# A change to a kernel

A Trainium2 kernel in Tile. Each change is traced through the code before it is run; then its result is given, and at the end why.

## The inputs

From the reference program:

~~~python
D_MODEL = 1024
BATCH = 1
SEQ = 256
DEPTH = 2
PLE_DIM = 256
MIX_WIDTH = 256
N_BRANCH = 4
S5_WIDTH = MIX_WIDTH
S5_GROUP = 16
S5_GROUPS = S5_WIDTH // S5_GROUP
S5_STATE = 64
MLA_HEADS = 4
MLA_NOPE = 64
MLA_ROPE = 32
MLA_V = 64
MLA_Q_LORA = 192
MLA_KV_LORA = 128
Q_BLOCK = 128
HG_HEADS = 4
HG_K = 64
HG_V = 64
HG_CHUNK = 16
RET_HEADS = 4
RET_K = 64
RET_V = 64
RET_CHUNK = 64
D_FF = 3584
N_EXPERTS = 8
TOP_K = 2
D_FF_EXPERT = 3584
MOE_BLOCK = 128
N_DENSE = (DEPTH + 1) // 2
N_MOE = DEPTH // 2
ROPE_BASE = 10000.0
EPS = 1e-5
NEG_INF = -1e30
ALPHA = (2 * DEPTH) ** 0.25
BETA = (8 * DEPTH) ** -0.25
IN_SPLITS = (S5_WIDTH, MLA_Q_LORA, MLA_KV_LORA, MLA_ROPE,
             HG_HEADS * HG_K, HG_HEADS * HG_K, HG_HEADS * HG_V, HG_HEADS * HG_V,
             RET_HEADS * RET_K, RET_HEADS * RET_K, RET_HEADS * RET_V, RET_HEADS * RET_V,
             N_BRANCH * D_MODEL)
D_IN = sum(IN_SPLITS)
kernel_name = 'hybrid_gated_s5_mla_hgrn2_retnet_deepnorm'
~~~

The reference program's inputs, by name, type and shape:

~~~text
x: float32 [1, 256, 1024]
p: float32 [2, 1, 256, 256]
positions: int32 [1, 256]
w_in: float32 [2, 1024, 6752]
s5_a_re: float32 [2, 16, 64]
s5_a_im: float32 [2, 16, 64]
s5_log_dt: float32 [2, 16]
s5_b_re: float32 [2, 16, 64, 16]
s5_b_im: float32 [2, 16, 64, 16]
s5_c_re: float32 [2, 16, 16, 64]
s5_c_im: float32 [2, 16, 16, 64]
s5_d: float32 [2, 256]
s5_w_glu: float32 [2, 256, 256]
mla_q_norm: float32 [2, 192]
mla_kv_norm: float32 [2, 128]
mla_w_uq: float32 [2, 192, 384]
mla_w_ukv: float32 [2, 128, 512]
hg_lb_raw: float32 [2, 256]
hg_norm: float32 [2, 256]
ret_gn_g: float32 [2, 256]
ret_gn_b: float32 [2, 256]
w_branch: float32 [2, 4, 256, 1024]
w_o: float32 [2, 1024, 1024]
ln1_g: float32 [2, 1024]
ln1_b: float32 [2, 1024]
ff_w_gate: float32 [1, 1024, 3584]
ff_w_up: float32 [1, 1024, 3584]
ff_w_down: float32 [1, 3584, 1024]
moe_router: float32 [1, 1024, 8]
moe_w_gate: float32 [1, 8, 1024, 3584]
moe_w_up: float32 [1, 8, 1024, 3584]
moe_w_down: float32 [1, 8, 3584, 1024]
ple_w_gate: float32 [2, 1024, 1024]
ple_w_proj: float32 [2, 256, 1024]
ln2_g: float32 [2, 1024]
ln2_b: float32 [2, 1024]
~~~

## The kernel

This version passes the check below. Parts that the changes do not touch are left out, as marked.

~~~python
import math
from contextlib import ExitStack
import numpy as np
import concourse.bass as bass
import concourse.tile as tile
from concourse import mybir
from concourse._compat import with_exitstack
F32 = mybir.dt.float32
F32R = mybir.dt.float32r
I32 = mybir.dt.int32
U8 = mybir.dt.uint8
U32 = mybir.dt.uint32
# ... lines 13 to 16 left out
P = 128
T = 256
NT = 2
D = 1024
KD = D // P
DEPTH = 2
DIN = 6752
FF = 3584
NE = 8
# ... lines 26 to 28 left out
C_E = 0
# ... lines 30 to 70 left out
def split_const(x, bits, n):
    out = []
    for _ in range(n - 1):
# ... lines 74 to 81 left out
def tile_trunk(ctx, tc, x, p, positions, w_in, s5_a_re, s5_a_im, s5_log_dt, s5_b_re, s5_b_im, s5_c_re, s5_c_im,
               s5_d, s5_w_glu, mla_q_norm, mla_kv_norm, mla_w_uq, mla_w_ukv, hg_lb_raw, hg_norm,
               ret_gn_g, ret_gn_b, w_branch, w_o, ln1_g, ln1_b, ff_w_gate, ff_w_up, ff_w_down,
               moe_router, moe_w_gate, moe_w_up, moe_w_down, ple_w_gate, ple_w_proj, ln2_g, ln2_b,
               cst_d, msk_d, out, dbg=None, stop=None):
    nc = tc.nc
    V, G_, S, PE = nc.vector, nc.gpsimd, nc.scalar, nc.tensor
# ... lines 89 to 91 left out
    wp = ctx.enter_context(tc.tile_pool(name="wp", bufs=1))
    act = ctx.enter_context(tc.tile_pool(name="act", bufs=1))
    sm = ctx.enter_context(tc.tile_pool(name="sm", bufs=4))
    drp = ctx.enter_context(tc.tile_pool(name="drp", bufs=1, space=bass.MemoryType.DRAM))
    ph = {}
# ... lines 97 to 100 left out
    def mm_bank(name):
        return ps.tile([P, 512], F32, tag="mm", bufs=4, name=name)
    def ax_bank(name):
        return ps.tile([P, 512], F32, tag="ax", bufs=4, name=name)
    def tmp(name, shape=None):
        return ph["tmp"].tile(shape or [P, 512], F32, tag="t2", bufs=ph["t2"], name=name)
    class Stream:
        def __init__(self):
# ... lines 109 to 115 stand in the diff
            self.blocks.append(src)
            for n, c in enumerate(cuts):
                self.pieces.append((key + (n,), b, c, n == len(cuts) - 1))
        def load(self, cuts=1):
            b = self.loaded
            if b < len(self.blocks):
                src = self.blocks[b]
                slot = self.free.pop(0)
                raw = slot[0].tile([P, src.shape[1], src.shape[2]], F32, tag=slot[1], bufs=slot[2], name="raw")
                n = src.shape[1] // cuts
                for c in range(cuts):
                    nc.sync.dma_start(raw[:, c * n:(c + 1) * n, :], src[:, c * n:(c + 1) * n, :])
                self.raws[b] = raw, slot
                self.loaded += 1
        def start(self, n=None, cuts=1):
            for _ in range(len(self.free) if n is None else n):
                self.load(cuts)
        def grow(self, slots):
# ... lines 134 to 140 stand in the diff
                src = self.raws[b][0][:, r, c]
# ... lines 142 to 152 stand in the diff
                self.parts[self.split] = (hi, lo)
                self.split += 1
                if last:
                    self.free.append(self.raws.pop(b)[1])
                    self.load()
        def take(self, *key, further=True):
            assert self.pieces[self.used][0][:-1] == key, (self.pieces[self.used], key)
            self.ahead(self.used + (len(self.pair) if further else 1))
            r = self.parts.pop(self.used)
            self.used += 1
            return r
        def next(self):
            self.ahead(self.used + len(self.pair))
    RAW_BUFS, HL_BUFS, MORE_BUFS = 3, 3, 11
    T2, Y_BUFS = 12, 2
    ws = Stream()
    ALL = slice(None)
    def halves(n, per):
        return [(slice(r, r + per), ALL) for r in range(0, n, per)]
    side = []
    def start_side(gen):
        side.append([gen, 0])
        return side[-1]
    def pump():
        for s_ in list(side):
            s_[1] -= 1
            if s_[1] <= 0:
                step_side(s_)
    def step_side(s_):
        try:
            s_[1] = next(s_[0]) or 1
        except StopIteration:
            side.remove(s_)
    def drain_side(s_, what=""):
        n = 0
        while s_ in side:
            step_side(s_)
            n += 1
        if n and dbg is not None:
            print("drained", what, n)
    def mm3(o, ah, al, bh, bl, start, stop):
        PE.matmul(o, ah, bh, start=start, stop=False)
        PE.matmul(o, ah, bl, start=False, stop=False)
        PE.matmul(o, al, bh, start=False, stop=stop)
    def rows(t, r0, k, c0, n, ld):
        return dr(t, r0 * ld + c0, [[ld, P], [ld * P, k], [1, n]])
    x_mid = drp.tile([T, D], F32, name="x_mid")
    x_rows = drp.tile([T, D], F32, name="x_rows")
# ... lines 201 to 204 left out
        for tt in range(NT):
# ... lines 206 to 214 left out
    ident = cst[:, C_E:C_E + P]
# ... lines 216 to 263 left out
    def setup(ready, pad):
# ... lines 265 to 282 left out
        for tt in range(NT):
# ... lines 284 to 302 left out
        S.activation(rcos, angr, AF.Sin, scale=0.5)
        S.activation(stab, thr, AF.Sin)
        S.activation(hh, thr, AF.Sin, scale=0.5)
# ... lines 306 to 319 left out
        V.tensor_scalar(ctab, hh, 1.0, None, op0=OP.add)
# ... lines 321 to 331 left out
        V.tensor_tensor(near, zc, z, op=OP.is_equal)
        V.copy_predicated(em, near, ser)
        yield 1
        nre, nim, den, t1, t2 = (small(n) for n in ("nre", "nim", "den", "t1", "t2"))
        V.tensor_scalar(mag, em, 1.0, None, op0=OP.add)
# ... lines 337 to 385 left out
    def s5_setup(i, s5, pad, bank, turn):
# ... lines 387 to 413 left out
        s5v = [ph["tmp"].tile([P, 8, 4, 32], F32, tag="t4", bufs=ph["t4"], name=n) for n in ("s5vr", "s5vi")]
        w = ph["tmp"].tile([P, 8, 4, 32], F32, tag="t4", bufs=ph["t4"], name="s5w")
# ... lines 416 to 443 left out
        for r in range(2):
            yield from turn()
            for h in range(2):
                tp = bank("vtp")
# ... lines 448 to 479 left out
        s5.update(q=s5q, vt=vt, toep=toep, dec=dec, c=rtc[:, gs, :], s=rts[:, gs, :], d=d_col(i))
    def split_out(hi, lo, src, scale=None):
        if scale is None:
            S.activation(hi, src, AF.Copy)
            V.tensor_sub(lo, src, hi.bitcast(F32))
        else:
            S.activation(hi, src, AF.Copy, scale=scale)
            V.scalar_tensor_tensor(lo, src, scale, hi.bitcast(F32), op0=OP.mult, op1=OP.subtract)
    def new_parts():
        return [act.tile([P, KD, T], F32R, tag=t, bufs=1, name=t) for t in ("xh", "xl")]
    def channel_parts(src, tt, hi, lo):
        tsl = slice(tt * P, tt * P + P)
        for h in range(2):
            tp = ax_bank("xtp")
# ... lines 494 to 507 left out
    def normalize(src, tt, mv, gb, dst=None, halves=(0, 1)):
# ... lines 509 to 518 left out
            t = [ph["more"][0].tile([P, 2, 512], F32, tag="ye", bufs=2, name="gb") for _ in range(2)]
# ... lines 520 to 524 left out
    def proj_tok(hi, lo, key, n, name, pieces=4, by_tile=False):
        banks = [mm_bank(name) for _ in range(NT)]
        def products(q, tt, w):
            tsl = slice(tt * P, tt * P + P)
            for r in range(2):
                kk = 2 * q + r
# ... lines 531 to 546 left out
    def proj_feat(hi, lo, key, nf, name):
        banks = [mm_bank(name) for _ in range(nf // 2)]
        per = 8 // nf
        for q in range(KD // per):
            wh, wl = ws.take(*key, q // 2)
            for r in range(per):
                kk = per * q + r
# ... lines 554 to 571 left out
    def s5_mixer(i, up, s5, res):
# ... lines 573 to 591 left out
        V.tensor_tensor_scan(wr, dec, za, 0.0, op0=OP.mult, op1=OP.add)
        yield 1
        V.tensor_tensor_scan(wi, dec, zc_, 0.0, op0=OP.mult, op1=OP.add)
# ... lines 595 to 617 left out
        V.tensor_scalar(y2, y2, 0.044715, 1.0, op0=OP.mult, op1=OP.add)
        V.tensor_mul(y2, y2, ya)
        S.activation(y2, y2, AF.Tanh, scale=math.sqrt(2.0 / math.pi))
        yield 1
        V.scalar_tensor_tensor(ya, y2, 1.0, ya, op0=OP.add, op1=OP.mult)
# ... lines 623 to 640 left out
        S.activation(sg, zps, AF.Tanh, scale=0.5)
# ... lines 642 to 644 left out
        hi, lo = y_parts("ya")
        split_out(hi.rearrange("p f t -> p (f t)"), lo.rearrange("p f t -> p (f t)"), sg, 0.5)
        res[0] = (hi, lo)
    def s5_input(ups):
        up = tmp("up", [P, 8, 64])
# ... lines 650 to 658 left out
    def tok_to_y(src, name, scale=None):
        tp = ax_bank(name)
# ... lines 661 to 663 left out
        hi, lo = y_parts(name)
# ... lines 665 to 667 left out
        t = ph["tmp"].tile([P, 256], F32, tag="rowb", bufs=3, name=name)
# ... lines 669 to 671 left out
        t = ph["tmp"].tile([P, 256], F32, tag="silu", bufs=2, name=name)
        S.activation(t, ps_ap, AF.Tanh, scale=0.5)
        o = ph["tmp"].tile([P, 256], F32, tag="gate", bufs=4, name=name + "g")
        V.scalar_tensor_tensor(o, t, 1.0, ps_ap, op0=OP.add, op1=OP.mult)
        return o
    def hgrn_in(i, qps, fps):
        own = act.tile([P, 4, 512], F32, tag="pr", bufs=1, name="hg")
# ... lines 679 to 682 left out
        S.activation(th_, qps, AF.Tanh, scale=0.5)
        over = tmp("over")
        V.scalar_tensor_tensor(over, fps, -1.0, xm, op0=OP.mult, op1=OP.subtract)
        V.scalar_tensor_tensor(q, th_, 1.0, qps, op0=OP.add, op1=OP.mult)
        S.activation(e, xm, AF.Exp)
        l1, l2 = tmp("l1"), tmp("l2")
        S.activation(l1, e, AF.Ln, bias=1.0)
# ... lines 690 to 712 left out
    def hgrn_mixer(i, q, k, pm, sm_, late, res):
# ... lines 714 to 718 left out
        bk = heads_scores(f2(k), f2(q), (T0, T1), (T0, T1), "hgd")
        for h in range(2):
            V.tensor_tensor(A[h], bk[h].rearrange("p (l t) -> p l t", l=4), idb, op=OP.mult)
        for j in range(8):
            m = 1 << j
            vw = lambda t: t.rearrange("p (n h m) -> p n h m", h=2, m=m)
            E, X = tmp("hgE"), tmp("hgX")
# ... lines 726 to 739 left out
            if j < 7:
                bk = heads_scores(f2(X), f2(X), (T0, T1), (T0, T1), "hgl")
# ... lines 742 to 744 left out
            else:
                bk = heads_scores(f2(X), f2(X), (T0,), (T1,), "hgo")
                off = [ph["tmp"].tile([P, 2, P], F32, tag="O%d" % h, bufs=1, name="hgO%d" % h) for h in range(2)]
# ... lines 748 to 759 left out
        for tt in range(NT):
# ... lines 761 to 768 left out
        for tt in range(NT):
# ... lines 770 to 787 left out
        V.tensor_tensor(vw(a), src, cos, op=OP.mult)
        V.tensor_tensor(vw(b), src, sin, op=OP.mult)
# ... lines 790 to 793 left out
        for tt in range(NT):
# ... lines 795 to 800 left out
    def ret_mixer(i, rs, late, res):
        yield 2
        rT = ph["tmp"].tile([P, 4, T], F32, tag="t4", bufs=ph["t4"], name="rT")
        for tt in range(NT):
            tp = ax_bank("rtp")
# ... lines 806 to 811 left out
        off = [ph["tmp"].tile([P, 2, P], F32, tag="O%d" % h, bufs=1, name="rO%d" % h) for h in range(2)]
        bk = heads_scores(kT, qT, (T0, T1), (T0, T1), "rs")
# ... lines 814 to 818 left out
        bk = heads_scores(kT, qT, (T0,), (T1,), "ro")
# ... lines 820 to 829 left out
        V.tensor_reduce(mu, o8, axis=AX.X, op=OP.add)
# ... lines 831 to 835 left out
        gbs = [ph["tmp"].tile([P, 256], F32, tag="gateb", bufs=2, name="rgbt") for _ in range(NT)]
        for tt in range(NT):
# ... lines 838 to 845 left out
        for tt in range(NT):
# ... lines 847 to 852 left out
    def mla_mixer(i, cn, res):
        t3 = lambda name, shape: ph["tmp"].tile(shape, F32, tag="t3", bufs=3, name=name)
# ... lines 855 to 861 left out
        for tt in range(NT):
# ... lines 863 to 867 left out
        kpe = ph["tmp"].tile([P, NT, 32], F32, tag="kpe", bufs=1, name="kpe")
        for tt in range(NT):
# ... lines 870 to 873 left out
        for tt in range(NT):
# ... lines 875 to 878 left out
        for tt in range(NT):
# ... lines 880 to 889 left out
        for tt in range(NT):
# ... lines 891 to 901 left out
        for tt in range(NT):
# ... lines 903 to 909 left out
        qT = ph["tmp"].tile([P, 4, T], F32, tag="t4", bufs=ph["t4"], name="mqT")
        kT = ph["tmp"].tile([P, 4, T], F32, tag="t4", bufs=ph["t4"], name="mkT")
        for src, dst in ((qs, qT), (ks, kT)):
            for tt in range(NT):
                tp = ax_bank("mtp")
# ... lines 915 to 921 left out
        units = [(0, (0, 1, 2, 3)), (1, (0, 1)), (1, (2, 3))]
        scs = []
        for tt, hs in units:
            n = (tt + 1) * P
            sp = ax_bank("msc")
            for c, h in enumerate(hs):
# ... lines 928 to 935 left out
            for c, h in enumerate(hs):
# ... lines 937 to 939 left out
        for (tt, hs), sc in zip(units, scs):
            wt = tmp("mwt")
            tp = ax_bank("mwp")
            for c in range(4):
                PE.transpose(tp[:, c * P:(c + 1) * P], sc[:, c * P:(c + 1) * P], ident)
            S.copy(wt, tp)
            yield 1
            o = ax_bank("mo")
            for c, h in enumerate(hs):
# ... lines 949 to 958 left out
        yield from y_turn(1)
# ... lines 960 to 963 left out
    def plan_ffn(add, units, wg, wu, wd, r_in, r_out):
        last = None
        for e in units:
            for j in range(7):
                for nm, w in (("fg", wg), ("fu", wu)):
                    for h in range(2):
                        add((nm, e, j, h), r_in(w, e, 4 * h, 4, 512 * j, 512), halves(4, 2))
                if last:
# ... lines 972 to 977 stand in the diff
    def plan(i):
        def win(key, c0, n, per):
            a = 4 if n > 256 else 8
            for b in range(KD // a):
                ws.add((key, i, b), rows(w_in, i * D + a * b * P, a, c0, n, DIN), halves(a, per))
        def gate(n, h):
            win(("g", n, h), 2656 + n * D + 512 * h, 512, 2)
        def branch(n):
            ws.add(("br", n, i), rows(w_branch, (i * 4 + n) * 256, 2, 0, D, D), [(ALL, slice(0, 512)), (ALL, slice(512, D))])
        def ple(c):
            ws.add(("pg", i, c), rows(ple_w_gate, i * D, 8, 256 * c, 256, D), halves(8, 4))
        cols_ = {"ig": (1120, 512, 2), "qf": (608, 512, 2), "u": (0, 256, 4), "c": (256, 352, 2), "qk": (1632, 512, 2),
                 "vg": (2144, 512, 2)}
        for q in SEQ[i]:
            if q in cols_:
                win(q, *cols_[q])
# ... lines 994 to 997 left out
        for c in range(4):
            ws.add(("wo", i, c), rows(w_o, i * D + 2 * c * P, 2, 0, D, D), halves(2, 1))
        ws.add(("pp", i), rows(ple_w_proj, i * 256, 2, 0, D, D), [(ALL, slice(0, 512)), (ALL, slice(512, D))])
        l = i // 2
        for c in range(4):
            ple(c)
        if i % 2 == 0:
            plan_ffn(ws.add, [0], ff_w_gate, ff_w_up, ff_w_down,
# ... lines 1006 to 1012 stand in the diff
        res, hl, rl = {}, {}, {}
        def prepare_s5():
            pad = act.tile([P, 2048], F32, tag="x", bufs=1, name="pad")
            yield from setup(ready, pad)
            yield from s5_setup(0, s5, pad, ax_bank, lambda: ())
        def val_gate(key, late, by_tile=False):
            b = proj_tok(xh, xl, key, 512, "pvg", by_tile=by_tile)
# ... lines 1020 to 1024 left out
            late.update(v=v, g=g)
            pump()
        first_ = start_side(prepare_s5()) if i == 0 else None
        gens = {}
        def sec_ig():
            val_gate(("ig", i), hl, True)
        def sec_qf():
            qf = proj_feat(xh, xl, ("qf", i), 4, "pqf")
            while "lb" not in ready:
                step_side(first_)
            gens[2] = start_side(hgrn_mixer(i, *hgrn_in(i, qf[0], qf[1]), hl, res))
            pump()
        def sec_u():
            u = proj_feat(xh, xl, ("u", i), 2, "pu")
            gens[0] = start_side(s5_mixer(i, s5_input(u[0]), s5, res))
            pump()
        def sec_c():
            c = proj_tok(xh, xl, ("c", i), 352, "pc")
            cs = ph["tmp"].tile([P, NT, 352], F32, tag="cs", bufs=1, name="cs")
            for tt in range(NT):
                S.copy(cs[:, tt, :], c[tt][:, 0:352])
            gens[1] = start_side(mla_mixer(i, cs, res))
            pump()
        def sec_qk():
            qk = proj_tok(xh, xl, ("qk", i), 512, "pqk")
            gens[3] = start_side(ret_mixer(i, ret_rope(qk), rl, res))
            pump()
# ... lines 1052 to 1055 left out
        def gates(n, h):
            pool, tag = ((ph["pool"], "thg"), (act, "pr"), (act, "x"), (act, "pr"))[ORDER.index(n)]
            if h == 0:
                thg[n] = pool.tile([P, KD, T], F32, tag=tag, bufs=1, name="thg")
            if tag == "x" and first_:
                drain_side(first_, "S5 matrices")
# ... lines 1062 to 1070 left out
        def branch(n, first=False, last=False):
            drain_side(gens[n], "mixer %d of layer %d" % (n, i))
# ... lines 1073 to 1076 left out
            for h in range(2):
                wh, wl = ws.take("br", n, i)
# ... lines 1079 to 1102 left out
        drain_side(gens[ORDER[3]], "mixer %d of layer %d" % (ORDER[3], i))
# ... lines 1104 to 1108 left out
        for tt in range(NT):
# ... lines 1110 to 1149 left out
        ws.eng = V
        return parts
    def out_proj(i, mh, ml, xt, pj):
# ... lines 1153 to 1156 left out
        todo, late = [], 5
        ptp = []
        for kk in range(KD):
# ... lines 1160 to 1171 left out
        def add(tt, h, b):
            hs = slice(512 * h, 512 * h + 512)
            V.scalar_tensor_tensor(xt[:, tt, hs], xt[:, tt, hs], ALPHA, b, op0=OP.mult, op1=OP.add)
        def embed(h):
            wh, wl = ws.take("pp", i, further=False)
            hs = slice(512 * h, 512 * h + 512)
            for tt in range(NT):
                tsl = slice(tt * P, tt * P + P)
                b = ax_bank("ppp")
                for kk in range(2):
                    mm3(b, ptp[0][:, kk, tsl], ptp[1][:, kk, tsl], wh[:, kk, :], wl[:, kk, :], kk == 0, kk == 1)
                for c in range(2):
                    S.activation(pj[2 * h + c][:, tt, :], b[:, 256 * c:256 * c + 256], AF.Copy, scale=0.5)
        xh, xl = ln_parts(xt, add, gb, todo, banks, [lambda: embed(0), lambda: embed(1)])
        pr = act.tile([P, NT, D], F32, tag="pr", bufs=1, name="pr")
        S.mul(pr, xt, ALPHA)
        return xt, xh, xl, pr
    def ple_quarter(i, c, xh, xl, pj, pr):
        b = mm_bank("ppg")
        w = [ws.take("pg", i, c, further=q == 0) for q in range(2)]
        for tt in range(NT):
            tsl = slice(tt * P, tt * P + P)
            for kk in range(KD):
                wh, wl = w[kk // 4]
                mm3(b[:, tt * T:tt * T + T], xh[:, kk, tsl], xl[:, kk, tsl], wh[:, kk % 4, :], wl[:, kk % 4, :],
                    kk == 0 and tt == 0, kk == KD - 1 and tt == 1)
            pump()
        t = tmp("plt", [P, NT, 256])
        cs = slice(256 * c, 256 * c + 256)
        S.activation(t, b.rearrange("p (a n) -> p a n", a=2), AF.Tanh, scale=0.5)
        V.scalar_tensor_tensor(t, t, 1.0, pj[c], op0=OP.add, op1=OP.mult)
        G_.tensor_tensor(pr[:, :, cs], pr[:, :, cs], t, op=OP.add)
    def ffn(units, nt, before, down_end):
        def up_feat(u, j):
            bk = {}
            hi, lo = u["x"]
            for w in ("fg", "fu"):
                bk[w] = [mm_bank("pff") for _ in range(2)]
                for q in range(4):
                    wh, wl = u["take"](w, j, q // 2)
                    for r in range(2):
                        kk = 2 * q + r
                        for f in range(4):
                            fs = slice(f * P, f * P + P)
                            mm3(bk[w][f // 2][:, (f % 2) * T:(f % 2 + 1) * T], wh[:, r, fs], wl[:, r, fs],
                                hi[:, kk, :], lo[:, kk, :], kk == 0 and f % 2 == 0, kk == KD - 1 and f % 2 == 1)
                    pump()
            h2 = hidden()
            for b in range(2):
                g = tmp("ffg")
                S.activation(g, bk["fg"][b], AF.Silu)
                V.tensor_mul(g, g, bk["fu"][b])
                split_out(*(t[:, 2 * b:2 * b + 2, :].rearrange("p f t -> p (f t)") for t in h2), g)
# ... lines 1225 to 1269 stand in the diff
                if late and c == 0:
                    ws.widen([])
                lh, ll = (t[:, c, :] for t in h2)
                if c >= 4 - late:
                    todo.append(((lh, ll), w, kk == 0, kk == 27))
                    continue
                for tt in range(nt):
                    tsl = slice(tt * P, tt * P + P)
                    for h in range(2):
# ... lines 1279 to 1295 stand in the diff
        res = []
        def add(tt, h, b):
            hs = slice(512 * h, 512 * h + 512)
            V.tensor_add(pr[:, tt, hs], pr[:, tt, hs], b)
        def end(u, todo):
            res.extend(ln_parts(pr, add, gb, todo, u["acc"], [fill0, lambda: drain_side(s5_)]))
        def turn():
            while not ph["spare"]:
                yield 1
        pad = ph["pool"].tile([P, 2, D], F32, tag="gain1", bufs=1, name="pad").rearrange("p a d -> p (a d)")
        s5_ = start_side(s5_setup(i + 1, s5, pad, mm_bank, turn))
        def fill0():
            ph["spare"] = True
            for _ in range(4):
                step_side(s5_)
        ffn([dict(x=(xh, xl), take=lambda w, *k, **kw: ws.take(w, 0, *k, **kw))], NT, lambda n, j: None, end)
        return res
    def router(i):
        l = i // 2
        wr = tmp("wr", [P, KD, NE])
        wrh, wrl = (ph["pool"].tile([P, KD, NE], F32R, tag="wr" + n, bufs=1, name="wr" + n) for n in "hl")
        nc.sync.dma_start(wr, dr(moe_router, l * D * NE, [[NE, P], [NE * P, KD], [1, NE]]))
        split_out(wrh, wrl, wr)
        return wrh, wrl
    def moe(i, xt, xh, xl, pj, pr, wr, more, gains, write):
        l = i // 2
        iota = cst[:, C_IOTA:C_IOTA + P]
        pos, rank, sel, gw = (sm.tile([P, NT, NE], F32, tag=t, bufs=1, name=t) for t in ("pos", "rank", "sel", "gw"))
        nums = sm.tile([P, 2, NT], U32, tag="nums", bufs=1, name="nums")
        cnt = sm.tile([P, 1], I32, tag="cnt", bufs=1, name="cnt")
        def route():
            lg = sm.tile([P, NT, NE], F32, tag="lg", bufs=1, name="lg")
            mx = sm.tile([P, NT], F32, tag="rmx", bufs=1, name="rmx")
            low = cst[:, C_LOW:C_LOW + 64].rearrange("p (e j) -> p e j", e=8)
            lp, lq = ax_bank("lp"), ax_bank("lq")
            for kk in range(KD):
                mm3(lp[0:8, 0:T], wr[0][:, kk, :], wr[1][:, kk, :], xh[:, kk, :], xl[:, kk, :], kk == 0, kk == KD - 1)
            lgt = tmp("lgt")
            S.copy(lgt[0:8, 0:T], lp[0:8, 0:T])
            for tt in range(NT):
                PE.transpose(lq[:, 8 * tt:8 * tt + 8], lgt[0:8, tt * P:tt * P + P], ident[0:8, 0:8])
            V.tensor_copy(lg, lq[:, 0:16].rearrange("p (a e) -> p a e", a=2))
            lj = lg[:, :, None, :].to_broadcast([P, NT, 8, 8])
            le = lg[:, :, :, None].to_broadcast([P, NT, 8, 8])
            ones = tmp("ones")
            G_.memset(ones[:, 0:P], 1.0)
            c1 = tmp("c1", [P, NT, 8, 8])
            c2 = tmp("c2", [P, NT, 8, 8])
            V.tensor_reduce(mx, lg, axis=AX.X, op=OP.max, negate=True)
            for tt in range(NT):
                S.activation(gw[:, tt, :], lg[:, tt, :], AF.Exp, bias=mx[:, tt:tt + 1])
            V.tensor_tensor(c2, lj, le, op=OP.is_equal)
            V.tensor_tensor(c1, lj, le, op=OP.is_gt)
            V.tensor_tensor(c2, c2, low[:, None, :, :].to_broadcast([P, NT, 8, 8]), op=OP.mult)
            V.tensor_add(c1, c1, c2)
            V.tensor_reduce(rank, c1, axis=AX.X, op=OP.add)
            V.tensor_scalar(sel, rank, 1.5, None, op0=OP.is_lt)
            V.tensor_mul(gw, gw, sel)
# ... lines 1354 to 1360 stand in the diff
            PE.matmul(pp[:, 16:32], ones[:, 0:P], se, start=True, stop=True)
            V.tensor_copy(pos, pp[:, 0:16].rearrange("p (a e) -> p a e", a=2))
            V.tensor_add(pos[:, 1, :], pos[:, 1, :], pp[:, 16:24])
            all_ = sm.tile([P, NE], F32, tag="all", bufs=1, name="all")
            V.tensor_copy(all_, pp[:, 16:24])
            V.tensor_add(all_, all_, pp[:, 24:32])
            cmx = sm.tile([P, 1], F32, tag="cmx", bufs=1, name="cmx")
            V.tensor_reduce(cmx, all_, axis=AX.X, op=OP.max)
            V.tensor_copy(cnt, cmx)
        def prepare(pcol, scol, wcol, e):
            oh = ph["pool"].tile([P, NT, P], F32, tag="oh", bufs=1, name="oh")
            wt = sm.tile([P, NT, 2], F32, tag="wt", bufs=2, name="wt")
            for tt in range(NT):
                V.tensor_scalar(oh[:, tt, :], iota, pcol(tt), scol(tt), op0=OP.is_equal, op1=OP.mult)
                G_.tensor_copy(wt[:, tt, 0:1], wcol(tt))
                G_.tensor_copy(wt[:, tt, 1:2], cst[:, C_TOK + tt:C_TOK + tt + 1])
            yield 1
            tp = ax_bank("ohp")
            for tt in range(NT):
                PE.matmul(tp[:, 256:258], oh[:, tt, :], wt[:, tt, :], start=tt == 0, stop=tt == 1)
            if e.get("turned"):
                e["ohT"] = ohT = ph["pool"].tile([P, T], F32R, tag="ohT", bufs=1, name="ohT")
                for tt in range(NT):
                    PE.transpose(tp[:, tt * P:tt * P + P], oh[:, tt, :], ident)
            idx = sm.tile([P, 1], U32, tag="idx", bufs=2, name="idx")
            V.tensor_copy(idx, tp[:, 257:258])
            e["ws"] = sm.tile([P, 1], F32, tag="ws", bufs=2, name="ws")
            S.copy(e["ws"], tp[:, 256:257])
# ... lines 1389 to 1395 stand in the diff
                both = act.tile([P, 2, KD, P], F32R, tag="xl" if e.get("odd") else "xh", bufs=1, name="ghl")
                gh, gl = both[:, 0], both[:, 1]
            e["x"] = gh, gl
            for k4 in range(2):
                b = ax_bank("gat")
                for k in range(4):
                    ks = slice((4 * k4 + k) * P, (4 * k4 + k + 1) * P)
                    PE.transpose(b[:, k * P:(k + 1) * P], xg[:, ks], ident)
                split_out(*(t[:, 4 * k4:4 * k4 + 4, :].rearrange("p k t -> p (k t)") for t in (gh, gl)), b)
                yield 1
# ... lines 1406 to 1409 left out
        def combine(e, parts):
            yield 1
            for tt in range(NT):
                for h, (yh, yl) in enumerate(parts):
                    cb = ax_bank("cmb")
                    PE.matmul(cb, e["ohT"][:, tt * P:tt * P + P], yh, start=True, stop=False)
                    PE.matmul(cb, e["ohT"][:, tt * P:tt * P + P], yl, start=False, stop=True)
# ... lines 1417 to 1423 stand in the diff
                yh, yl = both[:, 0], both[:, 1]
# ... lines 1425 to 1431 stand in the diff
            nc.scalar.dma_start(y_rows[e["n"] * P:(e["n"] + 1) * P, :], y)
        def numbers():
            zero = tmp("zero")
            G_.memset(zero[0:1, :], 0.0)
            for h in range(2):
                nc.gpsimd.dma_start(y_rows[NONE:NONE + 1, 512 * h:512 * h + 512], zero[0:1, :])
            va, vb = (sm.tile([P, NT, NE], F32, tag=t, bufs=1, name=t) for t in ("va", "vb"))
            for e in range(NE - 1):
                V.tensor_scalar(va[:, :, e], pos[:, :, e], float(e * P - NONE), None, op0=OP.add)
            V.memset(va[:, :, NE - 1], 0.0)
            V.tensor_scalar(vb, pos, float(P), None, op0=OP.is_lt)
# ... lines 1443 to 1446 left out
                V.tensor_scalar(vb, rank, float(k), None, op0=OP.is_equal)
                V.tensor_mul(vb, vb, va)
                f = sm.tile([P, NT], F32, tag="nf", bufs=2, name="nf")
                V.tensor_reduce(f, vb, axis=AX.X, op=OP.add)
                V.tensor_copy(nums[:, k, :], f)
                yield 1
# ... lines 1453 to 1472 stand in the diff
                cb = ax_bank("cmb")
                PE.matmul(cb, e["ohT"][:, tt * P:tt * P + P].bitcast(F32), y, start=True, stop=True)
                V.tensor_add(pr[:, tt, hs], pr[:, tt, hs], cb)
# ... lines 1476 to 1504 stand in the diff
        with tc.If(many > P):
            rest = sm.tile([P, 3, NT, NE], F32, tag="rest", bufs=1, name="rest")
            V.tensor_scalar(rest[:, 0], pos, -float(P), None, op0=OP.add)
            V.tensor_copy(rest[:, 1], sel)
            V.tensor_copy(rest[:, 2], gw)
            with tc.For_i(0, NE, 1) as ei:
                now = sm.tile([P, 3, NT], F32, tag="now", bufs=1, name="now")
                V.tensor_copy(now, rest[:, :, :, 0])
                nxt = sm.tile([P, 3, NT, NE - 1], F32, tag="nxt", bufs=1, name="nxt")
                V.tensor_copy(nxt, rest[:, :, :, 1:NE])
                V.tensor_copy(rest[:, :, :, 0:NE - 1], nxt)
                more = Stream()
# ... lines 1517 to 1528 stand in the diff
                    V.bn_stats(st[tt][:, h, :], pr[:, tt, 512 * h:512 * h + 512])
            write(pr, st, gb)
    def write(src, st, gb):
        o = act.tile([P, NT, D], F32, tag="xh", bufs=1, name="o")
        mv = [sm.tile([P, 3], F32, tag="mv", name="mv") for _ in range(NT)]
        for tt in range(NT):
            V.bn_aggr(mv[tt][:, 0:2], st[tt])
            rsqrt_eps(mv[tt][:, 1:2], 1.0, 1)
        G_.tensor_scalar(mv[1][:, 2:3], mv[1][:, 0:1], mv[1][:, 1:2], -1.0, op0=OP.mult, op1=OP.mult)
        hs = slice(512, 1024)
# ... lines 1539 to 1541 left out
        for tt, h in ((0, 0), (0, 1), (1, 0), (1, 1)):
            if (tt, h) != (1, 1):
                normalize(src, tt, mv[tt], gb, o, (h,))
            hs = slice(512 * h, 512 * h + 512)
# ... lines 1546 to 1550 left out
    ws.start(1, 2)
    ws.start(1)
    small_loads(nc.sync)
    ws.start()
    ready, s5 = set(), {}
    xh, xl = new_parts()
    for tt in range(NT):
        channel_parts(x0, tt, xh, xl)
    for i in range(DEPTH):
        last = i == DEPTH - 1
        pool = tc.tile_pool(name="mix%d" % i, bufs=1, reuse_waits="tile")
        tpool = tc.tile_pool(name="tmp%d" % i, bufs=1, reuse_waits="tile", side="right")
        ph.update(pool=pool.__enter__(), tmp=tpool.__enter__(), t2=T2, t4=3, y=Y_BUFS, branches=0, turns=0)
        ph.pop("left", None)
        order = tc.manual_schedule(engines={mybir.EngineType.SP})
        def end():
            if "left" not in ph:
                ph["left"] = 0
                order.__enter__()
                tpool.__exit__(None, None, None)
                if last:
# ... lines 1572 to 1578 stand in the diff
            ph["left"] -= n
        (mh, ml), xt = mixers(i, xh, xl, s5, ready, end)
        assert not side
        order.__exit__(None, None, None)
        if ph["left"]:
# ... lines 1584 to 1590 stand in the diff
        pj = [ph["pool"].tile([P, NT, 256], F32, tag="ht" + "hl"[c % 2], bufs=2, name="pj") for c in range(4)]
        wr = router(i) if i % 2 else None
        xt, xh, xl, pr = out_proj(i, mh, ml, xt, pj)
        dump("x1_%d" % i, xt)
        if i % 2 == 0:
            gb = gain_rows(ln2_g, ln2_b, i, (ph["pool"], "gain2", 1))
            xh, xl = dense(i, xh, xl, pj, pr, gb, s5)
            for tt in range(NT):
                nc.sync.dma_start(x_mid[tt * P:(tt + 1) * P, :], pr[:, tt, :])
        else:
            moe(i, xt, xh, xl, pj, pr, wr, more, lambda: gain_rows(ln2_g, ln2_b, i, ws.free.pop(0)), write)
        dump("x2_%d" % i, pr)
        pool.__exit__(None, None, None)
_INS = ['x', 'p', 'positions', 'w_in', 's5_a_re', 's5_a_im', 's5_log_dt', 's5_b_re', 's5_b_im', 's5_c_re', 's5_c_im',
        's5_d', 's5_w_glu', 'mla_q_norm', 'mla_kv_norm', 'mla_w_uq', 'mla_w_ukv', 'hg_lb_raw', 'hg_norm',
        'ret_gn_g', 'ret_gn_b', 'w_branch', 'w_o', 'ln1_g', 'ln1_b', 'ff_w_gate', 'ff_w_up', 'ff_w_down',
        'moe_router', 'moe_w_gate', 'moe_w_up', 'moe_w_down', 'ple_w_gate', 'ple_w_proj', 'ln2_g', 'ln2_b']
_OUTS = [((1, 256, 1024), 'float32')]
def kernel(**inputs):
# ... lines 1610 to 1612 left out
    from concourse import mybir as _mybir
    from concourse.bass_utils import run_bass_kernel_spmd as _run
    nc = _bacc.Bacc("TRN2", target_bir_lowering=False, num_devices=1)
    arrays, args = {}, []
    consts = dict(zip(("cst", "msk"), const_blocks()))
    for name in _INS + ["cst", "msk"]:
        a = _np.ascontiguousarray(inputs[name] if name in inputs else consts[name])
        arrays[f"in_{name}_dram"] = a
        args.append(nc.dram_tensor(f"in_{name}_dram", a.shape, _mybir.dt.from_np(a.dtype), kind="ExternalInput").ap())
    for i, (shape, dtype) in enumerate(_OUTS):
        dt = _mybir.dt.from_np(_np.dtype(dtype))
        args.append(nc.dram_tensor(f"out_{i}_dram", shape, dt, kind="ExternalOutput").ap())
# ... lines 1625 to 1629 left out
~~~

## The check

Each version is built for the chip and then run in the instruction-level simulator with its race detector on. The run must end, and the outputs must be finite and agree with the reference within bounds. A version can fail by a data race, a semaphore race, a deadlock, NaN or inf, wrong values, a read of memory that it has not written, or a refusal by the build. The simulator fills memory that was never written with NaN and refuses most reads of bytes that still belong to an earlier tile. Tile gives a tile its slot at its first write; tiles of one tag take their slots in the order in which the code first writes them, while other ready work may be reordered; a deadlock over slots is found when the kernel is built. The race detector takes semaphore waits and drains, with what follows from them, as order. Queue order serves between TensorE's matmuls and transposes, except in the row-tile case below; on another engine it does not order a compute instruction's write after an earlier compute instruction's read, whatever the distance. It also counts as data races, when nothing orders them, two engines on one PSUM bank and 32-partition quadrant, reads included; two matmuls from different row tiles of one tiling mode into one bank and quadrant; and two Pool instructions in which different Q7 cores both read or both write the same 16 partitions, the cores being counted from each operand's start partition. A wait on an engine's compute instruction covers its earlier compute instructions. Most reads of SBUF or PSUM bytes last written under another tensor's name are refused, padding included.

## Change 1, to the kernel above

~~~diff
--- before.py
+++ after.py
@@ -109,7 +109,7 @@
             self.blocks, self.loaded, self.raws = [], 0, {}
             self.pieces, self.split, self.used, self.parts = [], 0, 0, {}
             self.free = [(wp, "raw", RAW_BUFS)] * RAW_BUFS
-            self.pair = [(wp, None, HL_BUFS)] * HL_BUFS
+            self.pair = [((wp, "pair", HL_BUFS), None)] * HL_BUFS
             self.eng = V
         def add(self, key, src, cuts):
             b = len(self.blocks)
@@ -134,7 +134,9 @@
             self.free += slots
             self.start()
         def widen(self, slots):
-            self.pair = [q for q in self.pair if q[0] is wp] + slots
+            self.pair = [q for q in self.pair if q[0][0] is wp] + [(q, None) for q in slots]
+        def double(self, slots):
+            self.pair = [(q[0], m) for q, m in zip(self.pair, slots)]
         def ahead(self, upto):
             while self.split < min(upto, len(self.pieces)):
                 key, b, (r, c), last = self.pieces[self.split]
@@ -142,11 +144,12 @@
                 slot = self.pair.pop(0)
                 self.pair.append(slot)
                 shape = [P, src.shape[1], src.shape[2]]
-                if slot[1]:
-                    both = slot[0].tile([P, 2] + shape[1:], F32R, tag=slot[1], bufs=slot[2], name="wparts")
+                n = shape[1] * shape[2]
+                if n <= 1024:
+                    both = slot[0][0].tile([P, 2] + shape[1:], F32R, tag=slot[0][1], bufs=slot[0][2], name="wparts")
                     hi, lo = both[:, 0], both[:, 1]
                 else:
-                    hi, lo = (wp.tile(shape, F32R, tag=t, bufs=HL_BUFS, name="w" + t) for t in ("hi", "lo"))
+                    hi, lo = (q[0].tile(shape, F32R, tag=q[1], bufs=q[2], name="w" + t) for q, t in zip(slot, ("hi", "lo")))
                 S.activation(hi, src, AF.Copy)
                 eng = self.eng
                 eng.tensor_tensor(lo, src, hi.bitcast(F32), op=OP.subtract)
@@ -972,6 +975,22 @@
                     plan_down(add, wd, r_out, *last)
                 last = e, j
         plan_down(add, wd, r_out, *last)
+    FE, PAIRS = 896, ((0, 3), (3, 7), (7, 10), (10, 14))
+    def plan_experts(add, units, wg, wu, wd, r_in, r_out):
+        last = None
+        def down():
+            e, j = last
+            for c in range(*PAIRS[j]):
+                add(("fd", e, c), r_out(wd, e, 2 * c, 2, 0, D), [(ALL, ALL)])
+        for e in units:
+            for j in range(4):
+                for nm, w in (("fg", wg), ("fu", wu)):
+                    for q in range(4):
+                        add((nm, e, j, q), r_in(w, e, 2 * q, 2, FE * j, FE), [(ALL, ALL)])
+                if last:
+                    down()
+                last = e, j
+        down()
     def plan_down(add, wd, r_out, e, j):
         for c in range(2):
             add(("fd", e, j, c), r_out(wd, e, 4 * j + 2 * c, 2, 0, D), halves(2, 1))
@@ -1006,7 +1025,7 @@
                      lambda w, e, r, k, c, n: rows(w, l * D + r * P, k, c, n, FF),
                      lambda w, e, r, k, c, n: rows(w, l * FF + r * P, k, c, n, D))
         else:
-            plan_ffn(ws.add, range(NE), moe_w_gate, moe_w_up, moe_w_down,
+            plan_experts(ws.add, range(NE), moe_w_gate, moe_w_up, moe_w_down,
                      lambda w, e, r, k, c, n: rows(w, (l * NE + e) * D + r * P, k, c, n, FF),
                      lambda w, e, r, k, c, n: rows(w, (l * NE + e) * FF + r * P, k, c, n, D))
     def mixers(i, xh, xl, s5, ready, end):
@@ -1225,45 +1244,12 @@
             return h2, None
         def hidden():
             return [ph["pool"].tile([P, 4, nt * P], F32R, tag="ht" + t, bufs=2, name="ht" + t) for t in "hl"]
-        def up_tok(u, j):
-            bk = {}
-            hi, lo = u["x"]
-            for w in ("fg", "fu"):
-                bk[w] = mm_bank("pff")
-                for q in range(4):
-                    wh, wl = u["take"](w, j, q // 2)
-                    for r in range(2):
-                        kk = 2 * q + r
-                        mm3(bk[w], hi[:, kk, :], lo[:, kk, :], wh[:, r, :], wl[:, r, :], kk == 0, kk == KD - 1)
-                    pump()
-            g = tmp("ffg")
-            S.activation(g, bk["fg"], AF.Silu)
-            V.tensor_mul(g, g, bk["fu"])
-            h2 = hidden()
-            def turn():
-                yield 1
-                tp = mm_bank("ftp")
-                for c in range(4):
-                    PE.transpose(tp[:, c * P:(c + 1) * P], g[:, c * P:(c + 1) * P], ident)
-                split_out(*h2, tp.rearrange("p (c t) -> p c t", c=4))
-            return h2, start_side(turn())
         def down(u, j, h2, side_, last):
             if side_:
                 drain_side(side_, "turn")
             if j == 0:
                 u["acc"] = [[ax_bank("pdn") for _ in range(2)] for _ in range(nt)]
             todo, late = [], 4 if last and nt > 1 else 0
-            if j == 6 and u.get("final"):
-                ws_ = [u["take"]("fd", j, c // 2) for c in range(4)]
-                for cs in ((0, 1), (2, 3)):
-                    for h in range(2):
-                        hs = slice(512 * h, 512 * h + 512)
-                        for c in cs:
-                            mm3(u["acc"][0][h], h2[0][:, c, :], h2[1][:, c, :], ws_[c][0][:, 0, hs], ws_[c][1][:, 0, hs],
-                                False, c == 3)
-                        if cs[0]:
-                            u["final"](h)
-                return
             for c in range(4):
                 kk = 4 * j + c
                 w = u["take"]("fd", j, c // 2, further=c <= 4 - late)
@@ -1279,17 +1265,72 @@
                         hs = slice(512 * h, 512 * h + 512)
                         mm3(u["acc"][tt][h], lh[:, tsl], ll[:, tsl], w[0][:, 0, hs], w[1][:, 0, hs], kk == 0, kk == 27)
                 pump()
-            if j == 6 and not u.get("final"):
+            if j == 6:
                 down_end(u, todo)
         pending = None
         for n, u in enumerate(units):
             for j in range(7):
                 before(n, j)
-                now = (u, j) + ((up_feat if nt > 1 else up_tok)(u, j))
+                now = (u, j) + up_feat(u, j)
                 if pending:
                     down(*pending, False)
                 pending = now
         down(*pending, True)
+    def experts(units, before, down_end):
+        def up(u, j):
+            bk = {}
+            hi, lo = u["x"]
+            cols_ = [slice(FE // 2 * h, FE // 2 * (h + 1)) for h in range(2)]
+            for w in ("fg", "fu"):
+                bk[w] = [mm_bank("pff")[:, 0:FE // 2] for _ in range(2)]
+                for q in range(4):
+                    wh, wl = u["take"](w, j, q)
+                    for h in range(2):
+                        for r in range(2):
+                            kk = 2 * q + r
+                            mm3(bk[w][h], hi[:, kk, :], lo[:, kk, :], wh[:, r, cols_[h]], wl[:, r, cols_[h]],
+                                kk == 0, kk == KD - 1)
+                    pump()
+            g = tmp("ffg", [P, FE])
+            for h in range(2):
+                S.activation(g[:, cols_[h]], bk["fg"][h], AF.Silu)
+                V.tensor_mul(g[:, cols_[h]], g[:, cols_[h]], bk["fu"][h])
+            def turn():
+                yield 1
+                h2 = [ph["pool"].tile([P, 7, P], F32R, tag="ht" + t, bufs=2, name="ht" + t) for t in "hl"]
+                u.setdefault("h", {})[j] = h2
+                for a, n in ((0, 4), (4, 3)):
+                    tp = ax_bank("ftp")
+                    for c in range(n):
+                        PE.transpose(tp[:, c * P:(c + 1) * P], g[:, (a + c) * P:(a + c + 1) * P], ident)
+                    split_out(*(t[:, a:a + n, :].rearrange("p c t -> p (c t)") for t in h2), tp[:, 0:n * P])
+            return start_side(turn())
+        def down(u, j, side_):
+            drain_side(side_, "turn")
+            if j == 0:
+                u["acc"] = [[ax_bank("pdn") for _ in range(2)]]
+            for c in range(*PAIRS[j]):
+                w = u["take"]("fd", c)
+                for h in range(2):
+                    hs = slice(512 * h, 512 * h + 512)
+                    for r in range(2):
+                        kk = 2 * c + r
+                        lh, ll = (t[:, kk % 7, :] for t in u["h"][kk // 7])
+                        mm3(u["acc"][0][h], lh, ll, w[0][:, r, hs], w[1][:, r, hs], kk == 0, kk == 27)
+                    if c == 13 and u.get("final"):
+                        u["final"](h)
+                pump()
+            if j == 3 and not u.get("final"):
+                down_end(u)
+        pending = None
+        for n, u in enumerate(units):
+            for j in range(4):
+                before(n, j)
+                now = u, j, up(u, j)
+                if pending:
+                    down(*pending)
+                pending = now
+        down(*pending)
     def dense(i, xh, xl, pj, pr, gb, s5):
         for c in range(4):
             ple_quarter(i, c, xh, xl, pj, pr)
@@ -1354,7 +1395,7 @@
             V.tensor_reduce(mx, gw, axis=AX.X, op=OP.add)
             V.reciprocal(mx, mx)
             V.tensor_tensor(gw, gw, mx[:, :, None].to_broadcast([P, NT, NE]), op=OP.mult)
-            yield 1
+            yield 2
             pp = ax_bank("pp")
             se = sel.rearrange("p a e -> p (a e)")
             PE.matmul(pp[:, 0:16], cst[:, C_L:C_L + P], se, start=True, stop=True)
@@ -1389,7 +1430,7 @@
             xg = rows_of(x_rows, idx, e.get("place", 0), "xg")
             if e.get("turned"):
                 S.copy(ohT, tp[:, 0:256])
-            yield 2 if e.get("first") else 14
+            yield 3 if e.get("first") else 5
             if e.get("first"):
                 gh, gl = (ph["more"][0].tile([P, KD, P], F32R, tag="ye", bufs=2, name="g" + t) for t in "hl")
             else:
@@ -1417,7 +1458,7 @@
                     hs = slice(512 * h, 512 * h + 512)
                     V.tensor_add(pr[:, tt, hs], pr[:, tt, hs], cb)
                     yield 1
-        def rest_end(e, todo):
+        def rest_end(e):
             parts = []
             for h in range(2):
                 both = ph["more"][0].tile([P, 2, 512], F32R, tag="ye", bufs=2, name="ye")
@@ -1425,7 +1466,7 @@
                 split_out(yh, yl, e["acc"][0][h], e["ws"])
                 parts.append((yh, yl))
             e["side"] = start_side(combine(e, parts))
-        def down_end(e, todo):
+        def down_end(e):
             y = ph["more"][0].tile([P, D], F32, tag="ye", bufs=2, name="ye")
             for h in range(2):
                 S.activation(y[:, 512 * h:512 * h + 512], e["acc"][0][h], AF.Copy, scale=e["ws"])
@@ -1453,20 +1494,20 @@
         def collect():
             for k in range(2):
                 got = [rows_of(y_rows, nums[:, k, tt:tt + 1], tt, "yg") for tt in range(NT)]
-                yield 14
+                yield 6
                 for tt in range(NT):
                     for h in range(2):
                         hs = slice(512 * h, 512 * h + 512)
                         V.tensor_add(pr[:, tt, hs], pr[:, tt, hs], got[tt][:, hs])
                         yield 1
-        r_ = start_side(route())
-        step_side(r_)
-        ple_quarter(i, 0, xh, xl, pj, pr)
-        ple_quarter(i, 1, xh, xl, pj, pr)
-        drain_side(r_, "route")
+        def first_rows():
+            yield from route()
+            yield 1
+            yield from prep(0)
         st = [sm.tile([P, 2, 6], F32, tag="st", name="st") for _ in range(NT)]
         def final(h):
             e, hs = es[-1], slice(512 * h, 512 * h + 512)
+            drain_side(state["c"], "rows of the others")
             y = tmp("yef")
             S.activation(y, e["acc"][0][h], AF.Copy, scale=e["ws"])
             for tt in range(NT):
@@ -1476,29 +1517,31 @@
                 V.bn_stats(st[tt][:, h, :], pr[:, tt, hs])
         es = [dict(n=e, first=e == 0, odd=e % 2, turned=e == NE - 1, place=e % 2, take=lambda w, *k, e=e, **kw: ws.take(w, e, *k, **kw)) for e in range(NE)]
         def prep(e):
-            return start_side(prepare(lambda tt: pos[:, tt, e:e + 1], lambda tt: sel[:, tt, e:e + 1],
-                                      lambda tt: gw[:, tt, e:e + 1], es[e]))
-        ws.widen([])
-        ws.grow([more] * 2)
+            return prepare(lambda tt: pos[:, tt, e:e + 1], lambda tt: sel[:, tt, e:e + 1],
+                                      lambda tt: gw[:, tt, e:e + 1], es[e])
         for tt in range(NT):
             nc.gpsimd.dma_start(x_rows[tt * P:(tt + 1) * P, :], xt[:, tt, :])
         both_ = act.tile([P, NT, D], F32, tag="x", bufs=1, name="rows")
         places = [both_[:, n, :] for n in range(2)]
-        state = {"p": prep(0)}
+        state = {"p": start_side(first_rows())}
         step_side(state["p"])
+        ple_quarter(i, 0, xh, xl, pj, pr)
+        ple_quarter(i, 1, xh, xl, pj, pr)
+        ws.widen([])
+        ws.double([more] * HL_BUFS)
         ple_quarter(i, 2, xh, xl, pj, pr)
         ple_quarter(i, 3, xh, xl, pj, pr)
         def before(e, j):
             if j == 0:
                 drain_side(state["p"], "preparation of %d" % e)
-            if j == 3 and e + 1 < NE:
-                state["p"] = prep(e + 1)
+            if j == 2 and e + 1 < NE:
+                state["p"] = start_side(prep(e + 1))
             if (e, j) == (1, 1):
                 start_side(numbers())
-            if (e, j) == (NE - 1, 2):
-                start_side(collect())
+            if (e, j) == (NE - 1, 1):
+                state["c"] = start_side(collect())
         es[-1]["final"] = final
-        ffn(es, 1, before, down_end)
+        experts(es, before, down_end)
         gb = gains()
         write(pr, st, gb)
         many = nc.values_load(cnt[0:1, 0:1], min_val=0, max_val=T)
@@ -1517,12 +1560,13 @@
                 def blk(w, e, r0, k, c0, n):
                     v = w[l, bass.ds(ei, 1)].rearrange("o (a p) n -> p (o a) n", p=P)
                     return v[:, r0:r0 + k, c0:c0 + n]
-                plan_ffn(more.add, [0], moe_w_gate, moe_w_up, moe_w_down, blk, blk)
+                plan_experts(more.add, [0], moe_w_gate, moe_w_up, moe_w_down, blk, blk)
                 more.start()
                 e_ = dict(turned=True, take=lambda w, *k, **kw: more.take(w, 0, *k, **kw))
                 drain_side(start_side(prepare(lambda tt: now[:, 0, tt:tt + 1], lambda tt: now[:, 1, tt:tt + 1],
                                               lambda tt: now[:, 2, tt:tt + 1], e_)))
-                ffn([e_], 1, lambda n, j: None, rest_end)
+                more.double([ph["more"]] * HL_BUFS)
+                experts([e_], lambda n, j: None, rest_end)
                 drain_side(e_["side"])
             for tt in range(NT):
                 for h in range(2):
@@ -1572,7 +1616,7 @@
                     mix_pool.__exit__(None, None, None)
                     more_pool = ctx.enter_context(tc.tile_pool(name="more", bufs=1, reuse_waits="tile", side="right"))
                     ph["more"] = more_pool, "more", MORE_BUFS
-                    ph["left"] = MORE_BUFS - 2
+                    ph["left"] = MORE_BUFS - 3
                     ph["gb1"] = gain_rows(ln1_g, ln1_b, i, None)
             n = min(ph["left"], 2)
             ws.grow([ph["more"]] * n if n else [])
@@ -1584,7 +1628,7 @@
             ws.grow([ph["more"]] * ph["left"])
         pool.__exit__(None, None, None)
         pool = tc.tile_pool(name="ffn%d" % i, bufs=1, reuse_waits="tile")
-        ph.update(pool=pool.__enter__(), t2=4, t4=3, y=0, spare=False)
+        ph.update(pool=pool.__enter__(), t2=4 - last, t4=3, y=0, spare=False)
         ph["tmp"] = ph["pool"]
         more = ph["more"] if last else (ph["pool"], "more", 2)
         ws.widen([more] * 2)
~~~

### Trace

1. The hunks in order.
- `Stream.__init__`: pair slots become `((wp, "pair", 3), None)`; tags "hi" and "lo" go.
- `widen`, `double`: `double` gives each pair slot a second slot.
- `ahead`: a piece with n ≤ 1024 takes one `both` tile; a larger one takes hi from `slot[0]` and lo from `slot[1]`.
- `plan_experts`, with `FE` = 896 and `PAIRS`; `plan` calls it for the MoE layer.
- `ffn` loses `up_tok` and the `final` branch.
- `experts`: 4 "mm" banks per `up`, `g` of [P, 896] in "t2", `h2` of [P, 7, P] in "hth"/"htl", "ftp" moves to "ax".
- Yield counts in `route`, `prepare`, `collect`; signatures of `rest_end`, `down_end`.
- `first_rows`; `final` drains `collect`; `x_rows`, `both_` and the ple quarters are reordered; `grow` gives way to `double`.
- The If branch uses `experts` and `more.double`.
- `ph["left"]` = 8; "t2" has 3 slots in the last layer.

2. Does a large piece meet `None` as its second slot? Every piece outside the experts has n ≤ 1024 (2×512, 2×352, 4×256, 1×1024). The plan order in layer 1 is wo, pp, pg (8 pieces), then experts (1792 and 2048). Before `double`, `pair` holds 5 slots. The take in quarter 1 with `further` true is the third pg piece, and it splits up to index 2+5, which is pg pieces 0 to 6. The second take has `further=False`. All are small. `ws.double` then runs before quarter 2. In the branch, `more.double` precedes the first `more.take`, and `start` only loads raw tiles. The order of these lines closes the question.

3. Slot counts and space. `both` at n = 1024 is 8 KiB; a single hi at n = 2048 is 8 KiB. "pair" × 3 = 24 KiB equals the old 2 × 3 × 4 KiB. In "more", raw slots number 8 and lo tiles 3, which gives 11. While `widen([more] * 2)` holds, 8 + 2 = 10. `take` splits up to `used + 3`, the current piece and two more, so 3 tiles of "pair" are live. "ht" grows from 2 KiB (`pj`) to 3.5 KiB over four slots, +6 KiB. "t2" goes from 4 × 2 KiB to 3 × 3.5 KiB, +2.5 KiB. The total cannot be formed from the printed lines.

4. Three "t2" slots in `route`. The first trip writes `lgt`, `ones`, `c2`, `c1` in that order. `lgt` is last read by the two transposes into `lq`, which need neither `c1` nor `c2`. So `c1` takes the slot of `lgt`. Live across `yield 2`: only `ones`, since `c1` and `c2` are read by `V.tensor_reduce(rank, ...)` and `tensor_add` before it. `wr` from `router` was released by its `split_out`. Quarter 0 pumps twice, so the rest of `route` is traced at the second pump, before `plt` is written. `ones` is released by `PE.matmul(pp[:, 16:32], ...)`. No cycle here. Any users of `tmp` inside `ln_parts` are left out.

5. `first_rows` timing. The second pump runs the end of `route` and `yield 1`. Quarter 1's first pump enters `prepare`, which reads `pos`, `sel`, `gw`, all written above. The second pump builds `idx` and gathers. `x_rows` is written by the gpsimd DMAs traced before, and `places` is bound before the first step. `both_` shares tag "x" with `xt`; its first write is the gather. If `xt` holds that slot, it is last read by the `x_rows` DMAs and `S.mul(pr, xt, ALPHA)`, both earlier. After `yield 3`, the first pump of quarter 3 writes `gh`, `gl` in "ye".

6. The "ht" ring against `PAIRS`. The trace order is up(0), up(1), down(0), up(2), down(1) and so on. `turn` of j takes its first step at the first pump of up(j+1) and writes `h2` at the second.
- down(0): c = 0..2, kk 0..5, reads h[0].
- down(1): c = 3..6, kk 6..13, reads h[0] row 6 and h[1].
- down(2): c = 7..9, kk 14..19, reads h[2].
- down(3): c = 10..13, kk 20..27, reads h[2] row 6 and h[3].
h[1] must wait until up(2): `turn(1)` is started at the end of up(1), but down(0) follows at once and pumps three times. So h[1] is written during down(0), at its second pump. Likewise h[2] is written during down(1), at the pump after c = 4. By then c = 3, the last reader of h[0], is traced, so with bufs=2 the slot is freed by earlier work. h[0] of the next expert is written in down(3) after c = 11; h[2] was last read at c = 10. For the last unit, down(2) writes h[3] after c = 8, with h[1] finished. The ring holds. The first h[0] of expert 0 is written in up(1), after all `pj` readers.

7. The "ax" ring of 4. `acc` holds 2 from down(0) to `down_end`. `turn` takes two "ftp" banks one after the other, each released by its `split_out`. `prepare` starts at j = 2: `tp` ("ohp") is written at the second pump of up(2) and read within that step, including `S.copy(ohT, ...)`. After 5 pumps "gat" banks follow at pumps 7 and 8, each released at once. The next expert's `acc` is first written in down(e+1, 0), after `down_end(e)` has read the old pair. `final` takes "cmb" while `acc[0][1]` is open: 2 + 2 = 4. No holder waits on a later instruction.

8. `gh`/`gl` slots. Expert 1 takes "xl", expert 2 takes "xh", written during up(e, 2) of the previous expert. The earlier holder is last read by up(e−1, 3) or the ple quarters, traced earlier. Expert 0 holds both "ye" slots until up(0, 3); `down_end(0)` comes later. Closed by trace order.

9. "mm" and "t2" in `up`. Each up writes four banks, each with one group of 448 columns and `start` at kk = 0. Up(j+1) needs the banks freed by Silu and the multiply of up(j), which need a slot for `g`. `g` of j is released by `turn(j)` inside the following down, so at most two are live, plus `zero` or `yef`. The reads cover only written columns: `[:, 0:448]` and `tp[:, 0:n * P]`.

10. `collect` now starts at (7, 1) and gathers rows of `y_rows`. down(6, 3) with `down_end(6)` is traced after up(7, 0), before `before(7, 1)`. So all seven blocks are written first. `numbers` starts at (1, 1) and ends long before. `places[1]` held `xg` of expert 7, read by transposes during up(6, 2). `drain_side(state["c"])` puts the additions to `pr` before `bn_stats`. `rows_of` is left out.

11. Key order. The plan gives fg q 0..3, fu q 0..3, then the previous down; the takes match. Row arithmetic: 4 × 896 = 3584 columns, and 14 × 2 × 128 = 3584 rows. In the branch, raw tiles use 3 "raw" slots and lo tiles need 3 of "more"; the slot popped by `gains` holds `gb` across the loop, and the remaining slots of `ws` have been released. If that slot is "raw", two remain for three loads, a situation set by list order, since `free` rotates.

12. Weighing. No printed line gives a certain fault. The riskiest new access is the write of h[j+1] into the slot of h[j−1] inside `down`; the pumps that step `turn` there come after the matmuls of each trip of `for c in range(*PAIRS[j])`, so it follows those of the first trip, which closes it. Open risks, in order: SBUF space from +8.5 KiB, then a slot deadlock from 3 "t2" slots or the slot of `gb`. The forecast is a pass.

Verdict before the run: it passes the check (chance of passing: 66 in 100).

### Result

The version deadlocked.

~~~text
DeadlockException: Deadlock detected!
Tile wlo_16399 (needed by I-16336, BassTileLoopBlock from kernel.py::1553) is waiting for a slot of tag 'more' of pool 'more' (bufs=11); only 1 of that tag's slots is held (by gb_16289), but this control-flow block can't start until as many are free as its body uses.
If the tiles on a line above must be live at the same time, raise bufs= for their tag or give some of them another tag.
  line 1669, in kernel: with _tile.TileContext(nc, schedule_with_timeline_sim=True) as tc:
~~~

## Trying a fix

The block at line 1553 is `with tc.For_i(0, NE, 1) as ei:`. It cannot start until tag "more" has as many free slots as its body uses. `more.double([ph["more"]] * HL_BUFS)` is the line that set this off: it puts every large `wlo` there. The 32 gate and up pieces and the 14 down pieces make 46 tiles, which evidently claim all 11 slots, although few are live at once. `gb_16289`, from `gb = gains()`, holds one slot, and its last reader is `write(pr, st, gb)` after the loop. Each therefore waits for the other. Step 11 counted live tiles instead. A repair must leave no gain tile live over the loop. A new tag for three 8 KiB tiles would cost 24 KiB, and a "raw" slot for `gb` would meet the same rule. Loading the gains again after the loop costs no space.

~~~diff
--- before.py
+++ after.py
@@ -1572,5 +1572,5 @@
                 for h in range(2):
                     V.bn_stats(st[tt][:, h, :], pr[:, tt, 512 * h:512 * h + 512])
-            write(pr, st, gb)
+            write(pr, st, gains())
     def write(src, st, gb):
         o = act.tile([P, NT, D], F32, tag="xh", bufs=1, name="o")
~~~

The first `gb` is now last read by the `write` before `tc.If`, so all 11 slots can be free when the loop starts. The second gain tile is first written after the loop, in a slot popped from `ws.free`, which by then holds every returned slot but one. The new risk is small: `gain_rows` is left out and now runs inside the If. Larger is the risk of a hidden fault, such as a slot wait on another tag or a race in `experts`. A pass is likelier. Chance of passing: 77 in 100.

The patched version passed the check.

The run confirms that the gain tile held across the loop was the fault; the patched version was not run on a chip. The patch cures it and keeps the whole change. It gives up one load of the gains for both writes: the branch loads them again after its loop. That a "raw" slot for `gb` "would meet the same rule" is only likely; no run tried it. That a repair "must leave no gain tile live over the loop" is too strict: as the message says, another tag is also a way, for `gb` or for the loop's lo tiles, if SBUF has the space. Whether the branch's body was executed is not shown.

## Why change 1 failed

The rule comes from the message: a control-flow block cannot start until as many slots of a tag are free as its body uses. A tile written before the loop and read after it by an instruction that depends on the loop, as `write(pr, st, gb)` does here through `pr`, keeps its slot throughout, so that slot cannot be freed for the body. The message prints no count for the body. With one slot held it exceeds 10, so it is all of the tag's.

Before the change the loop's `Stream` used only `wp` tags and never "more", so a gain tile in "more" was harmless there.

On a chip. The build stops while the instructions are being ordered, so no program exists and nothing reaches a chip.

The trace in hindsight. Step 11 visited the place and took the three list entries of `double` for the demand of the loop body: "lo tiles need 3 of "more"". It assumed that a loop's tiles need only the slots live at one time. `ahead` passes `bufs=q[2]`, which is `MORE_BUFS`, for every one of them.

The step saw that `gb` is held across the loop, tested only the case "If that slot is "raw"", and left it as "a situation set by list order". Both cases needed following: `free` holds only "raw" and "more" slots, and the body now uses both tags.

Step 12 ranked "the slot of `gb`" last. Its other risks, SBUF space and 3 "t2" slots, stand unchanged in the patched version and are no faults.

Step 6 has a slip that did not matter. Its timing of `turn`, first step at the first pump of up(j+1), holds only for j = 0 of the first unit, where no `down` comes between; so "h[1] must wait until up(2)" is false. The step itself goes on to place the write in down(0), and its conclusion on the ring stands.

To carry over. When a change makes the body of a control-flow block, such as a `tc.For_i`, use a tag that it did not use before, or more slots of it, list every tile of that tag that is written before the block and still read in it or after it. Where the body itself does not use those tiles, as with `gb` here, compare the free slots with what the body uses of the tag, likely its whole `bufs`, not with the tiles live at one time.
